# A change to a kernel

A Trainium2 kernel in Tile. Each change is traced through the code before it is run; then its result is given, and at the end why.

## The inputs

From the reference program:

~~~python
D_MODEL = 1024
BATCH = 1
SEQ = 1024
DEPTH = 1
CHUNK = 64
N_META = 16
EPS = 1e-6
POOL_GROUPS = 4
POOL_WINDOWS = (2, 4, 8, 16)
POOL_WIDTH = D_MODEL // 4
POOL_GDIM = POOL_WIDTH // POOL_GROUPS
CONV_WIDTH = D_MODEL // 4
CONV_KSIZE = 31
FOX_HEADS = 8
FOX_HEAD_DIM = 64
FOX_WIDTH = FOX_HEADS * FOX_HEAD_DIM
Q_BLOCK = 128
N_BRANCH = 3
IN_SPLITS = (POOL_WIDTH, CONV_WIDTH, CONV_WIDTH, FOX_WIDTH, FOX_WIDTH, FOX_WIDTH, FOX_HEADS, N_BRANCH * D_MODEL)
N_IN = sum(IN_SPLITS)
N_GROUPS = 4
EXPERTS_PER_GROUP = 4
N_EXPERTS = N_GROUPS * EXPERTS_PER_GROUP
TOP_K = 2
EXPERT_HIDDEN = D_MODEL // 4
kernel_name = "hybrid_pool_conv_fox_hmoe_meta"
_drawn_inputs = setup_inputs
def setup_inputs(seed: int = 0) -> dict:
    key = jax.random.key(seed)
    ks = jax.random.split(key, 32)
    f32 = jnp.float32
    nrm = lambda k, shape, s: (jax.random.normal(k, shape, f32) * s).astype(f32)
    D = D_MODEL
    return {
        "x": nrm(ks[0], (BATCH, SEQ, D), 1.0),
        "meta": nrm(ks[1], (N_META, D), 1.0),
        "norm1_g": 1.0 + nrm(ks[2], (DEPTH, D), 0.02),
        "w_in": nrm(ks[3], (DEPTH, D, N_IN), D ** -0.5),
        "b_forget": jax.random.uniform(ks[4], (DEPTH, FOX_HEADS), f32, 1.0, 6.0),
        "pool_w": nrm(ks[5], (DEPTH, POOL_GROUPS, POOL_GDIM, POOL_GDIM), POOL_GDIM ** -0.5),
        "pool_b": nrm(ks[6], (DEPTH, POOL_GROUPS, POOL_GDIM), 0.01),
        "pool_scale": 1.0 + nrm(ks[7], (DEPTH, POOL_WIDTH), 0.1),
        "conv_w": nrm(ks[8], (DEPTH, CONV_KSIZE, CONV_WIDTH), CONV_KSIZE ** -0.5),
        "conv_b": nrm(ks[9], (DEPTH, CONV_WIDTH), 0.01),
        "conv_ln_g": 1.0 + nrm(ks[10], (DEPTH, CONV_WIDTH), 0.02),
        "conv_ln_b": nrm(ks[11], (DEPTH, CONV_WIDTH), 0.01),
        "w_out_a": nrm(ks[12], (DEPTH, POOL_WIDTH, D), POOL_WIDTH ** -0.5),
        "w_out_b": nrm(ks[13], (DEPTH, CONV_WIDTH, D), CONV_WIDTH ** -0.5),
        "w_out_c": nrm(ks[14], (DEPTH, FOX_WIDTH, D), FOX_WIDTH ** -0.5),
        "w_o": nrm(ks[15], (DEPTH, D, D), D ** -0.5),
        "norm2_g": 1.0 + nrm(ks[16], (DEPTH, D), 0.02),
        "router_g": nrm(ks[17], (DEPTH, D, N_GROUPS), D ** -0.5),
        "router_g_b": nrm(ks[18], (DEPTH, N_GROUPS), 0.01),
        "router_e": nrm(ks[19], (DEPTH, D, N_EXPERTS), D ** -0.5),
        "router_e_b": nrm(ks[20], (DEPTH, N_EXPERTS), 0.01),
        "exp_w1": nrm(ks[21], (DEPTH, N_EXPERTS, D, EXPERT_HIDDEN), D ** -0.5),
        "exp_w3": nrm(ks[22], (DEPTH, N_EXPERTS, D, EXPERT_HIDDEN), D ** -0.5),
        "exp_w2": nrm(ks[23], (DEPTH, N_EXPERTS, EXPERT_HIDDEN, D), EXPERT_HIDDEN ** -0.5),
        "final_g": 1.0 + nrm(ks[24], (D,), 0.02),
    }
def setup_inputs(seed=0):
    import zlib
    import numpy as np
    out = dict(_drawn_inputs(seed))
    spreads = {}
    factors = {'norm1_g': 2.754,
     'pool_b': 23.799,
     'conv_b': 5.543,
     'conv_ln_g': 16.46,
     'conv_ln_b': 32.451,
     'router_g_b': 20.557,
     'router_e_b': 43.311,
     'final_g': 8.083,
     'norm2_g': 6.217}
    for name, (base, spread) in spreads.items():
        noise = np.random.default_rng([zlib.crc32(name.encode()), seed]).standard_normal(out[name].shape)
        drawn = base * np.exp(spread * noise) if base else spread * noise
        out[name] = __import__('jax').numpy.asarray(drawn.astype(out[name].dtype))
    for name, factor in factors.items():
        out[name] = (out[name] * factor).astype(out[name].dtype)
    return out
~~~

## The kernel

This version passes the check below. Parts that the changes do not touch are left out, as marked.

~~~python
from contextlib import ExitStack, nullcontext
import concourse.bass as bass
import concourse.tile as tile
from concourse import mybir
from concourse.masks import make_identity
F32 = mybir.dt.float32
F32R = mybir.dt.float32r
BF16 = mybir.dt.bfloat16
I32 = mybir.dt.int32
AF = mybir.ActivationFunctionType
ALU = mybir.AluOpType
AX = mybir.AxisListType
ET = mybir.EngineType
PSUM = bass.MemoryType.PSUM
DRAM = bass.MemoryType.DRAM
P = 128
D = 1024
S = 1024
M = 16
L = S + M
KT = D // P
NH = 8
HD = 64
NE = 16
FF = 256
EPS = 1e-6
NEG = -1e30
COL_A, COL_BV, COL_BG, COL_Q, COL_K, COL_V, COL_G = 0, 256, 512, 768, 1280, 1792, 2312
ABS_CHUNKS = [(0, 400), (400, 784), (784, 1040)]
REAL_CHUNKS = [(16, 528), (528, 1040)]
CAP = 1024
NDUMP = 128
NSLOT = 12
SLOT = 4192
def view(a, off, shape, dt=None):
    n = 1
    for s in shape:
        n *= s
    a = a[:, off:off + n]
    if dt is not None:
        a = a.bitcast(dt)
    if len(shape) == 2:
        a = a.rearrange("p (a b) -> p a b", b=shape[1])
    elif len(shape) == 3:
        a = a.rearrange("p (a b c) -> p a b c", b=shape[1], c=shape[2])
    return a
class Slots:
    def __init__(self, pool):
        self.pool, self.free, self.n = pool, list(range(NSLOT)), 0
    def take(self, dt=F32):
        i = self.free.pop(0)
        self.n += 1
        return Slot(self, i, self.pool.tile([P, SLOT], dt, name=f"slot{self.n}", tag=f"slot{i}"))
class Slot:
    def __init__(self, owner, i, ap, size=SLOT):
        self.owner, self.i, self.ap, self.at, self.size = owner, i, ap, 0, size
    def new(self, shape, dt=None):
        n = 1
        for s in shape:
            n *= s
        n = (n + 1) // 2 if dt == BF16 else n
        off = self.at
        self.at += (n + 7) // 8 * 8
        assert self.at <= self.size, (self.at, self.size)
        if dt == BF16:
            return self.ap[:, off:off + n].bitcast(BF16)
        return view(self.ap, off, shape, dt)
    def ring(self, n, bufs):
        return Ring([self.new([n]) for _ in range(bufs)])
    def free(self):
        self.owner.free.append(self.i)
class Ring:
    def __init__(self, bufs):
        self.b, self.i = bufs, 0
    def at(self, i, shape):
        return view(self.b[i % len(self.b)], 0, shape)
    def next(self, shape):
        self.i += 1
        return self.at(self.i - 1, shape)
class Banks:
    def __init__(self, ps, first, count, span=1):
        self.ps, self.first, self.n, self.span, self.i = ps, first, count // span, span, 0
    def next(self):
        b = self.first + (self.i % self.n) * self.span
        self.i += 1
        return self.ps[:, b:b + self.span, :] if self.span > 1 else self.ps[:, b, :]
def f32(ap):
    return ap.bitcast(F32)
def body(tc, A, out, dbg=None):
    nc = tc.nc
    sy, ac, ve, gp, pe = nc.sync, nc.scalar, nc.vector, nc.gpsimd, nc.tensor
    dbg = dbg or {}
    es = ExitStack()
    with es:
        sb = es.enter_context(tc.tile_pool(name="sb", bufs=1))
        pp = es.enter_context(tc.tile_pool(name="pp", bufs=1, space=PSUM))
        dr = es.enter_context(tc.tile_pool(name="dr", bufs=1, space=DRAM))
        ps = pp.tile([P, 8, 512], F32, name="ps")
        sl = Slots(sb)
        def small(tag, n, dt=F32):
            sl.n += 1
            return Slot(None, None, sb.tile([P, n], dt, name=f"{tag}_{sl.n}", tag=tag), n)
        dq = dr.tile([2, NH * HD, S], F32, name="dq")
        dk = dr.tile([2, NH * HD, L], F32, name="dk")
        dF = dr.tile([NH, 9 * P], F32, name="dF")
        dT = dr.tile([S + NDUMP, D], F32, name="dT")
        dH = dr.tile([S + NDUMP, D], F32, name="dH")
        dlist = dr.tile([NE * CAP, 2], F32, name="dlist")
        co = small("const", 408)
        c2 = small("c512", 512)
        ident = co.new([P])
        make_identity(nc, ident)
        identb = co.new([P], BF16)
        ve.tensor_copy(identb, ident)
        maskb = co.new([P], BF16)
        gp.memset(maskb, 0.0)
        gp.affine_select(out=maskb, in_=maskb, compare_op=ALU.is_ge, fill=NEG, base=0,
                         pattern=[[-1, P]], channel_multiplier=1)
# ... lines 119 to 124 left out
        gp.affine_select(out=tri, in_=tri, compare_op=ALU.is_ge, fill=0.0, base=0,
                         pattern=[[1, P]], channel_multiplier=-1)
# ... lines 127 to 142 left out
        def vec(nm, ct):
            c = vec_at[nm] + ct
            return cvec[:, c:c + 1]
# ... lines 146 to 149 left out
        for g in range(4):
            o = (g % 2) * 64
            sy.dma_start(poolw[o:o + 64, g // 2, o:o + 64], A["pool_w"][0][g])
        def split(raw, hi, lo, hi_eng=None, lo_eng=None):
            if hi_eng is ve or hi_eng is gp:
                hi_eng.tensor_copy(hi, raw)
            else:
                ac.copy(hi, raw)
            (lo_eng or ve).tensor_sub(lo, raw, f32(hi))
        def mm3(o, lh, ll, rh, rl):
            ops = list(zip(lh, rh)) + list(zip(lh, rl)) + list(zip(ll, rh))
            for i, (a, b) in enumerate(ops):
                pe.matmul(o, a, b, start=i == 0, stop=i == len(ops) - 1)
        def rms_stats(src, rows_, junk, st):
            ac.activation(junk, src, AF.Square, accum_out=st[:rows_, 0:1])
            ve.tensor_scalar(st[:rows_, 1:2], st[:rows_, 0:1], 1.0 / D, EPS, ALU.mult, ALU.add)
            gp.tensor_tensor(st[:rows_, 2:3], st[:rows_, 1:2], mhalf[:rows_], ALU.pow)
            return st[:rows_, 2:3]
        st = {}
# ... lines 169 to 171 left out
        gp.iota(pad_i, pattern=[[1, P]], base=S, channel_multiplier=0)
# ... lines 173 to 183 left out
        raw_r, hi_r, lo_r = (x.ring(1040, 4) for x in (s_raw, s_hi, s_lo))
        def load_unit(src, k, c, rings=None):
            rr, rh, rl = rings or (raw_r, hi_r, lo_r)
            raw = rr.next([k, c])
            sy.dma_start(raw, src)
            hi, lo = rh.next([k, c]), rl.next([k, c])
            split(raw, hi, lo)
            return hi, lo
        def win_unit(col, c=P, k0=0, k1=KT):
            return load_unit(w_in[:, k0:k1, col:col + c], k1 - k0, c)
        s_u = [sl.take(F32R) for _ in range(4)]
        u4 = [x.new([4, L]) for x in s_u]
        def UH(k):
            return u4[k // 4][:, k % 4, :]
        def UL(k):
            return u4[2 + k // 4][:, k % 4, :]
# ... lines 200 to 209 left out
        mm_bk = Banks(ps, 4, 4)
        def u_tile(src, n, col):
            xt = x_r.next([D])[:n]
            sy.dma_start(xt, src)
# ... lines 214 to 224 left out
        sig_of = {}
        def proj(w, c0, c1, m=P):
            hi, lo = w
            o = mm_bk.next()[:m, 0:c1 - c0]
            mm3(o, [hi[:, k, :] for k in range(KT)], [lo[:, k, :] for k in range(KT)],
                [UH(k)[:, c0:c1] for k in range(KT)], [UL(k)[:, c0:c1] for k in range(KT)])
            return o
        def do_bg(w, ct, ch):
            c0, c1 = ch
            if c0 == 0:
                sig_of[ct] = sg_r.next([L])
            ac.activation(sig_of[ct][:, c0:c1], proj(w, c0, c1), AF.Sigmoid)
        def do_bv(w, ct, ch):
            c0, c1 = ch
            ve.tensor_mul(glu[:, ct, M - 2 + c0:M - 2 + c1], proj(w, c0, c1), sig_of[ct][:, c0:c1])
        def do_a(w, ct, ch):
            c0, c1 = ch
            ac.copy(aT[:, ct, c0:c1], proj(w, c0, c1))
        qk_r = None
        def do_qk(w, hp, chunks, dst, scale, col0):
            for c0, c1 in chunks:
                o = proj(w, c0, c1)
                n, cs = c1 - c0, slice(c0 - col0, c1 - col0)
                hi = qk_r.next([512])[:, 0:n]
                lo = qk_r.next([512])[:, 0:n]
                ac.activation(hi, o, AF.Copy, scale=scale)
                ve.scalar_tensor_tensor(lo, o, scale, f32(hi), ALU.mult, ALU.subtract)
                gp.dma_start(dst[0, hp * P:(hp + 1) * P, cs], f32(hi))
                gp.dma_start(dst[1, hp * P:(hp + 1) * P, cs], f32(lo))
        pending = []
        def pump(n):
            for _ in range(min(n, len(pending))):
                pending.pop(0)()
# ... lines 258 to 265 left out
        for ci, ch in enumerate(ABS_CHUNKS):
# ... lines 267 to 273 left out
        def job(prep, comp):
            jobs.append((prep, comp))
        def run_jobs(js, look=2):
            prepped = {}
            for n in range(min(look, len(js))):
                prepped[n] = js[n][0]()
            for n in range(len(js)):
                if n + look < len(js):
                    prepped[n + look] = js[n + look][0]()
                js[n][1](prepped.pop(n))
        def per_chunk(fn, ct):
            def run(w):
                for ch in ABS_CHUNKS:
                    fn(w, ct, ch)
            return run
# ... lines 289 to 292 left out
        def start_b(_):
            s_x.free(), s_un.free()
            nonlocal qk_r
            s_qk, s_acc, s_ya = sl.take(F32R), sl.take(), sl.take(F32R)
            st["s_qk"], st["s_acc"], st["s_ya"] = s_qk, s_acc, s_ya
            qk_r = s_qk.ring(512, 8)
            st["acc"], st["sq"] = s_acc.new([2, S]), s_acc.new([2, S])
            st["yaT"] = s_ya.new([2, 2, S])
            queue_pool()
            queue_conv()
        job(lambda: None, start_b)
        POOL_OFF = 0
# ... lines 305 to 324 left out
            def finish(ct):
                yh, yl = st["yaT"][:, 0], st["yaT"][:, 1]
                for c in range(2):
                    o = mm_bk.next()
                    pe.matmul(o, poolw[:, ct, :], aT[:, ct, M + c * 512:M + c * 512 + 512], start=True, stop=True)
                    t = tmp_r.next([512])
                    ve.tensor_scalar(t, o, vec("pool_b", ct), vec("pool_scale", ct), ALU.add, ALU.mult)
                    split(t, yh[:, ct, c * 512:c * 512 + 512], yl[:, ct, c * 512:c * 512 + 512])
# ... lines 333 to 335 left out
        def queue_conv():
            acc = st["acc"]
            def tap(k, ct):
                src = glu[:, ct, k:k + S]
                wk = cvec[:, 31 * ct + k:31 * ct + k + 1]
                if k == 0:
                    ve.tensor_scalar(acc[:, ct, :], src, wk, vec("conv_b", ct), ALU.mult, ALU.add)
                else:
                    ve.scalar_tensor_tensor(acc[:, ct, :], src, wk, acc[:, ct, :], ALU.mult, ALU.add)
# ... lines 345 to 347 left out
            def ln_mean():
                st["s_yb"] = sl.take(F32R)
                st["ybT"] = st["s_yb"].new([2, 2, S])
                for c in range(2):
                    o = mm_bk.next()
                    cs = slice(c * 512, c * 512 + 512)
                    for ct in range(2):
                        pe.matmul(o, ones, acc[:, ct, cs], start=ct == 0, stop=ct == 1)
                    for ct in range(2):
                        ve.scalar_tensor_tensor(acc[:, ct, cs], o, -1.0 / 256, acc[:, ct, cs], ALU.mult, ALU.add)
                        ac.activation(st["sq"][:, ct, cs], acc[:, ct, cs], AF.Square)
# ... lines 359 to 373 left out
            def ln_out(ct):
                z, sq = acc[:, ct, :], st["sq"][:, ct, :]
                ve.tensor_mul(z, z, st["rs"])
                ve.tensor_scalar(z, z, vec("conv_ln_g", ct), vec("conv_ln_b", ct), ALU.mult, ALU.add)
                ac.activation(sq, z, AF.Sigmoid)
                ve.tensor_mul(sq, z, sq)
                yb = st["ybT"]
                split(sq, yb[:, 0, ct, :], yb[:, 1, ct, :])
            def ln_free():
                st["s_acc"].free(), s_glu.free()
            pending.extend([ln_mean, ln_var, lambda: ln_out(0), lambda: ln_out(1), ln_free])
        for hp in range(4):
            def kq(w, hp=hp, which=0):
                if which == 0:
                    do_qk(w, hp, ABS_CHUNKS, dk, 1.0, 0)
                else:
                    do_qk(w, hp, REAL_CHUNKS, dq, HD ** -0.5, M)
                pump(10)
            job(lambda hp=hp: win_unit(COL_K + hp * P), lambda w, hp=hp: kq(w, hp, 0))
            job(lambda hp=hp: win_unit(COL_Q + hp * P), lambda w, hp=hp: kq(w, hp, 1))
        def start_g(_):
            pump(1000)
            st["s_qk"].free()
            s_mg = [sl.take(), sl.take()]
            st["s_mg"] = s_mg
            st["mg4"] = [x.new([4, S]) for x in s_mg]
            s_mi = st["s_mi"] = sl.take()
            st["sig"], st["prd"] = s_mi.ring(512, 3), s_mi.ring(512, 3)
            s_wr = small("sm1024", 1024, F32R)
            st["wr"] = [s_mi.ring(256, 2), s_wr.ring(256, 2), s_wr.ring(256, 2)]
        def MG(dt):
            return st["mg4"][dt // 4][:, dt % 4, :]
        job(lambda: None, start_g)
        def gate(w, dt, c):
            g = proj(w, *REAL_CHUNKS[c])
            return g
        def out_unit(wname, nk, dt):
            wv = A[wname][0].rearrange("(k p) c -> p k c", p=P)
            return load_unit(wv[:, :, dt * P:(dt + 1) * P], nk, P, st["wr"])
        def branch(b, dt, w, wy, y, nk):
            yh, yl = y[:, 0], y[:, 1]
            hy, ly = wy
            for c in range(2):
                cs = slice(c * 512, c * 512 + 512)
                g = proj(w, *REAL_CHUNKS[c])
                sg = st["sig"].next([512])
                ac.activation(sg, g, AF.Sigmoid)
                o = mm_bk.next()
                mm3(o, [hy[:, k, :] for k in range(nk)], [ly[:, k, :] for k in range(nk)],
                    [yh[:, k, cs] for k in range(nk)], [yl[:, k, cs] for k in range(nk)])
                m = MG(dt)[:, cs]
                if b == 0:
                    ve.tensor_mul(m, sg, o)
                else:
                    t = st["prd"].next([512])
                    ve.tensor_mul(t, sg, o)
# ... lines 430 to 432 left out
                def comp(w, b=b, dt=dt, key=key, wn=wn):
                    branch(b, dt, w, out_unit(wn, 2, dt), st[key], 2)
                job(lambda b=b, dt=dt: win_unit(COL_G + b * D + dt * P), comp)
        def start_v(_):
            st["s_ya"].free(), st["s_yb"].free(), st["s_mi"].free()
            st["s_V"] = sl.take()
            st["V"], st["V8"] = st["s_V"].new([8, NH * HD]), small("sm1024", 1024).new([NH * HD])
            st["s_f"] = small("sm512", 512)
            st["lf"] = st["s_f"].new([NH, 9])
            gp.memset(st["lf"], 0.0)
        def VJ(j):
            return st["V"][:, j, :] if j < 8 else st["V8"]
        job(lambda: None, start_v)
        def v_half(ws, half):
            for j in range(9):
                m = min(P, L - j * P)
                o = mm_bk.next()[:m, 0:260]
                ops = []
                for kind in range(3):
                    for k in range(KT):
                        w = ws[k // 4][0 if kind != 1 else 1][:, k % 4, :]
                        u = (UL if kind == 2 else UH)(k)[:, j * P:j * P + m]
                        ops.append((u, w))
                for i, (u, w) in enumerate(ops):
                    pe.matmul(o, u, w, start=i == 0, stop=i == len(ops) - 1)
                n = 260 if half == 0 else 252
                ac.copy(VJ(j)[:m, half * 260:half * 260 + n], o[:, 0:n])
                if half:
                    ve.tensor_add(st["lf"][:m, :, j], o[:, 252:260], bfb[:m, :])
        for half in range(2):
            job(lambda half=half: (win_unit(COL_V + half * 260, 260, 0, 4), win_unit(COL_V + half * 260, 260, 4, 8)),
                lambda ws, half=half: v_half(ws, half))
        def forget(_):
            x_, t, u = (st["s_f"].new([72]) for _ in range(3))
            lf = st["lf"].rearrange("p a b -> p (a b)")
            lf3 = st["lf"]
            ve.scalar_tensor_tensor(x_, lf, -1.0, lf, ALU.mult, ALU.max)
            ac.activation(t, x_, AF.Exp, scale=-1.0)
            ac.activation(t, t, AF.Ln, bias=1.0)
            ve.scalar_tensor_tensor(u, lf, 0.0, t, ALU.min, ALU.subtract)
            u3 = u.rearrange("p (a b) -> p a b", b=9)
            gp.memset(x_, 0.0)
# ... lines 475 to 477 left out
            cum, tot = mm_bk.next()[:, 0:72], mm_bk.next()[:, 0:72]
            pe.matmul(cum, tri, x_, start=True, stop=True)
            pe.matmul(tot, ones, x_, start=True, stop=True)
            car = t.rearrange("p (a b) -> p a b", b=9)
            tot3 = tot.rearrange("p (a b) -> p a b", b=9)
            ve.memset(car[:, :, 0:1], 0.0)
            for j in range(8):
                ve.tensor_add(car[:, :, j + 1:j + 2], car[:, :, j:j + 1], tot3[:, :, j:j + 1])
            ve.scalar_tensor_tensor(u, cum, -1.0, t, ALU.mult, ALU.subtract)
            tp = mm_bk.next()[:72, 0:P]
            pe.transpose(tp, u, ident)
            fr = st["s_f"].new([P])
            ve.tensor_copy(fr[:72], tp)
            gp.dma_start(dF.rearrange("h (j c) -> (h j) c", c=P), fr[:72])
        job(lambda: None, forget)
        def start_c(_):
            st["s_gc"] = [sl.take(), sl.take()]
            st["gc4"] = [x.new([4, S]) for x in st["s_gc"]]
        def GC(dt):
            return st["gc4"][dt // 4][:, dt % 4, :]
        job(lambda: None, start_c)
        def gate_c(w, dt):
            for c in range(2):
                g = proj(w, *REAL_CHUNKS[c])
                ac.activation(GC(dt)[:, c * 512:c * 512 + 512], g, AF.Sigmoid)
        for dt in range(KT):
            job(lambda dt=dt: win_unit(COL_G + 2 * D + dt * P), lambda w, dt=dt: gate_c(w, dt))
        run_jobs(jobs)
        for x in s_u + [s_raw, s_hi, s_lo]:
            x.free()
        s_ot = [sl.take(F32R), sl.take(F32R)]
        oT = [x.new([4, S]) for x in s_ot]
        s_k1, s_k2, s_s, s_p, s_o = sl.take(F32R), sl.take(F32R), sl.take(), sl.take(), sl.take()
        stk_r = Ring(s_k1.ring(L, 4).b + s_k2.ring(L, 4).b)
        nf_r = s_s.ring(L, 2)
        s_r = Ring(s_s.ring(L, 2).b + s_p.ring(L, 1).b)
        pt_r = s_p.ring(9 * P, 2)
        on_r = s_o.ring(8 * P, 2)
        sm_r = small("sm512", 512).ring(24, 4)
        sc_bk = Banks(ps, 0, 4)
        pt_bk = Banks(ps, 4, 2)
        o_bk = Banks(ps, 6, 2)
        def chunks_of(i):
            w = P * i + M + P
            n = max(1, -(-w // 512))
            step = -(-(w // n + 1) // 2) * 2 if n > 1 else max(w, 256)
            cs, c = [], 0
            while c < w:
                e = min(c + step, max(w, 256))
                cs.append((c, e))
                c = e
            return w, cs
        def load_head(h):
            q, kh, kl = (stk_r.next([L]) for _ in range(3))
            hs = slice(h * HD, (h + 1) * HD)
            for part in range(2):
                p_ = slice(part * 64, part * 64 + 64)
                sy.dma_start(f32(q[p_, 0:S]), dq[part, hs, :])
                sy.dma_start(f32(kh[p_]), dk[0, hs, :])
                sy.dma_start(f32(kl[p_]), dk[1, hs, :])
            nf = nf_r.next([L])
            sy.dma_start(nf, dF[h, 0:L].partition_broadcast(P))
            return q, kh, kl, nf, sm_r.next([24])
        flip = [0]
        def evac(dst, src):
            flip[0] ^= 1
            if flip[0]:
                ve.tensor_copy(dst, src)
            else:
                ac.copy(dst, src)
        def s1(hd, i):
            q, kh, kl, nf, sm = hd
            w, cs = chunks_of(i)
            s = s_r.next([L])
            mn = sm[:, i:i + 1]
            for ci, (c0, c1) in enumerate(cs):
                o = sc_bk.next()
                last = c1 >= w
                e = min(c1, w)
                pe.matmul(o[:, 0:c1 - c0], q[:, i * P:(i + 1) * P], kh[:, c0:c1], start=True, stop=False)
                pe.matmul(o[:, 0:c1 - c0], q[:, i * P:(i + 1) * P], kl[:, c0:c1], start=False, stop=not last)
                if last:
                    pe.matmul(o[:, e - P - c0:e - c0], identb, maskb, start=False, stop=True)
                ve.tensor_tensor_reduce(out=s[:, c0:e], in0=o[:, 0:e - c0], in1=nf[:, c0:e], scale=-1.0,
                                        scalar=3.0e38 if ci == 0 else mn, op0=ALU.add, op1=ALU.min, accum_out=mn)
            ac.activation(s[:, 0:w], s[:, 0:w], AF.Exp, bias=mn, scale=-1.0, accum_out=sm[:, 8 + i:9 + i])
            return s
        def s2(s, i):
            pt = pt_r.next([9, P])
            for b0 in range(0, i + 2, 4):
                nb = min(4, i + 1 - b0)
                tp = pt_bk.next().rearrange("p (a b) -> p a b", b=P)
                for b in range(nb):
                    pe.transpose(tp[:, b, :], s[:, (b0 + b) * P:(b0 + b + 1) * P], ident)
                if nb > 0:
                    evac(pt[:, b0:b0 + nb, :], tp[:, 0:nb, :])
                if b0 + 4 > i + 1:
                    nb = max(nb, 0)
                    pe.transpose(tp[:M, nb, :], s[:, (i + 1) * P:(i + 1) * P + M], ident)
                    evac(pt[:M, i + 1, :], tp[:M, nb, :])
            return pt
        def s3(pt, o, h, i):
            for b in range(i + 2):
                m = P if b <= i else M
                pe.matmul(o[:, i * HD:(i + 1) * HD], pt[:m, b, :], VJ(b)[:m, h * HD:(h + 1) * HD],
                          start=b == 0, stop=b == i + 1)
        def head_end(hd, o, h):
            sm = hd[4]
            ve.reciprocal(sm[:, 16:24], sm[:, 8:16])
            if h % 2 == 0:
                st["on"] = on_r.next([8, P])
            on = st["on"]
            ve.tensor_mul(on[:, :, (h % 2) * HD:(h % 2) * HD + HD],
                          o.rearrange("p (a b) -> p a b", b=HD),
                          sm[:, 16:24].unsqueeze(2).to_broadcast([P, 8, HD]))
            if h % 2 == 1:
                for half in range(2):
                    tp = pt_bk.next().rearrange("p (a b) -> p a b", b=P)
                    for t in range(4):
                        pe.transpose(tp[:, t, :], on[:, half * 4 + t, :], ident)
                    hs = slice(half * 512, half * 512 + 512)
                    hi = oT[0][:, h // 2, hs]
                    tpf = tp.rearrange("p a b -> p (a b)")
                    ac.copy(hi, tpf)
                    ve.tensor_sub(oT[1][:, h // 2, hs], tpf, f32(hi))
        steps = [(h, i) for h in range(NH) for i in range(8)]
        heads, obank, sbuf, ptbuf = {}, {}, {}, {}
        heads[0] = load_head(0)
        for n in range(len(steps) + 3):
            if n < len(steps):
                h, i = steps[n]
                if i == 0 and h + 1 < NH:
                    heads[h + 1] = load_head(h + 1)
                sbuf[n] = s1(heads[h], i)
            if 0 <= n - 1 < len(steps):
                h, i = steps[n - 1]
                ptbuf[n - 1] = s2(sbuf.pop(n - 1), i)
            if 0 <= n - 2 < len(steps):
                h, i = steps[n - 2]
                if i == 0:
                    obank[h] = o_bk.next()
                s3(ptbuf.pop(n - 2), obank[h], h, i)
                if i == 7:
                    head_end(heads.pop(h), obank.pop(h), h)
        for x in (s_k1, s_k2, s_s, s_p, s_o, st["s_V"]):
            x.free()
        s_wo = [sl.take(F32R) for _ in range(4)]
        wo4 = [x.new([4, D]) for x in s_wo]
        def WO(part, k):
            return wo4[2 * part + k // 4][:, k % 4, :]
        s_y1, s_y2 = sl.take(), sl.take(F32R)
        raw_r = s_y1.ring(D, 2)
        prd = s_y1.ring(512, 2)
        st["wr"] = [s_y1.ring(512, 2), s_y2.ring(512, 3), s_y2.ring(512, 3)]
        mm_bk = Banks(ps, 0, 8)
        w_o = A["w_o"][0].rearrange("(k p) c -> p k c", p=P)
        def yc_job(w, dt):
            raw = raw_r.next([D])
            sy.dma_start(raw, w_o[:, dt, :])
            split(raw, WO(0, dt), WO(1, dt))
            hy, ly = w
            for c in range(2):
                cs = slice(c * 512, c * 512 + 512)
                o = mm_bk.next()
                mm3(o, [hy[:, k, :] for k in range(4)], [ly[:, k, :] for k in range(4)],
                    [oT[0][:, k, cs] for k in range(4)], [oT[1][:, k, cs] for k in range(4)])
                t = prd.next([512])
                ve.tensor_mul(t, GC(dt)[:, cs], o)
                m = MG(dt)[:, cs]
                gp.tensor_add(m, m, t)
        run_jobs([(lambda dt=dt: out_unit("w_out_c", 4, dt), lambda w, dt=dt: yc_job(w, dt)) for dt in range(KT)])
        for x in s_ot + st["s_gc"] + [s_y1, s_y2]:
            x.free()
        moe_and_out(tc, nc, A, out, dbg, sl, small, ps, ident, ones, split, mm3, rms_stats, st, WO, s_wo, st_r,
                    dT, dH, dlist)
def moe_and_out(tc, nc, A, out, dbg, sl, small, ps, ident, ones, split, mm3, rms_stats, st, WO, s_wo, st_r,
                dT, dH, dlist):
    sy, ac, ve, gp, pe = nc.sync, nc.scalar, nc.vector, nc.gpsimd, nc.tensor
    x2 = A["x"][0]
    s_w = []
    s_rw = sl.take()
    raw_free = s_rw.ring(D, 3).b
    tt_r = s_rw.ring(KT * P, 1)
    w13, w2 = [], []
    def weight_slots(n13, n2):
        for _ in range(n13):
            pair = sl.take(F32R), sl.take(F32R)
            s_w.extend(pair)
            w13.append([x.new([KT, 512]) for x in pair])
        for _ in range(n2):
            x = sl.take(F32R)
            s_w.append(x)
            w2.append([x.new([2, D]), x.new([2, D])])
    def pieces13(e):
        for half, nm in enumerate(("exp_w1", "exp_w3")):
            src = A[nm][0, e].rearrange("(k p) c -> p k c", p=P)
            fs = slice(half * FF, half * FF + FF)
            for q in range(2):
                ks = slice(q * 4, q * 4 + 4)
                yield [4, FF], src[:, ks, :], lambda ks=ks, fs=fs: [w[:, ks, fs] for w in w13[e % 3]]
    def pieces2(e):
        src = A["exp_w2"][0, e].rearrange("(k p) c -> p k c", p=P)
        for k in range(2):
            yield [D], src[:, k, :], lambda k=k: [w[:, k, :] for w in w2[e % 2]]
    def all_units():
        yield from pieces13(0)
        yield from pieces2(0)
        yield from pieces13(1)
        for e in range(NE - 1):
            if e + 2 < NE:
                yield from pieces13(e + 2)
            yield from pieces2(e + 1)
    unit_src, loaded = enumerate(all_units()), []
    def feed(most=8):
        while raw_free and most:
            nxt_ = next(unit_src, None)
            if nxt_ is None:
                return
            n, (shape, src, parts) = nxt_
            buf = raw_free.pop(0)
            raw = view(buf, 0, shape)
            sy.dma_start(raw, src)
            loaded.append((buf, lambda raw=raw, parts=parts, n=n: split(
                raw, *parts(), ve if n % 6 == 1 else ac, gp if n % 5 in (1, 3) else ve)))
            most -= 1
    def unit():
        buf, fn = loaded.pop(0)
        fn()
        raw_free.append(buf)
        feed(1)
    weight_slots(1, 1)
    s_m, s_xt = sl.take(F32R), sl.take()
    mh_r, ml_r = s_m.ring(KT * P, 2), s_m.ring(KT * P, 2)
    x_r, t_r = s_xt.ring(D, 2), s_xt.ring(D, 2)
    rt_r = small("sm512", 512).ring(128, 3)
    c3, ls = small("c512", 512), small("lists", 2 * P + 96)
    g2 = small("sm1024", 1024).new([D])
# ... lines 715 to 724 left out
    gp.affine_select(out=ltb, in_=ltb, compare_op=ALU.is_gt, fill=0.0, base=0, pattern=[[1, P]], channel_multiplier=-1)
# ... lines 726 to 736 left out
    gp.iota(tid_i, pattern=[[P, 8]], base=0, channel_multiplier=1)
    ve.tensor_copy(tid, tid_i)
    dl3 = dlist.rearrange("(a p) c -> a (p c)", p=P)
    wo_bk = Banks(ps, 0, 4, 2)
    tr_bk = Banks(ps, 4, 2)
    sm_bk = Banks(ps, 6, 2)
    def p4_tile(i):
        ts = slice(i * P, (i + 1) * P)
        xt = x_r.next([D])
        sy.dma_start(xt, x2[ts, :])
        mh, ml = mh_r.next([KT, P]), ml_r.next([KT, P])
        for q in range(2):
            ks = slice(q * 4, q * 4 + 4)
            split(mg4[q][:, :, ts], mh[:, ks, :], ml[:, ks, :])
        o = wo_bk.next()
        for c in range(2):
            cs = slice(c * 512, c * 512 + 512)
            mm3(o[:, c, :], [mh[:, k, :] for k in range(KT)], [ml[:, k, :] for k in range(KT)],
                [WO(0, k)[:, cs] for k in range(KT)], [WO(1, k)[:, cs] for k in range(KT)])
        h2 = xt
        ve.tensor_add(h2, o.rearrange("p a b -> p (a b)"), xt)
# ... lines 758 to 763 left out
    def logits(t):
        tt = tt_r.next([KT, P])
        for half in range(2):
            tp = tr_bk.next().rearrange("p (a b) -> p a b", b=P)
            for k in range(4):
                kk = half * 4 + k
                pe.transpose(tp[:, k, :], t[:, kk * P:(kk + 1) * P], ident)
            if half:
                ve.tensor_copy(tt[:, 4:8, :], tp)
            else:
                ac.copy(tt[:, 0:4, :], tp)
        o = sm_bk.next()[:, 0:20]
        for k in range(KT):
            pe.matmul(o, tt[:, k, :], rw[:, k, :], start=k == 0, stop=k == KT - 1)
        return o
    def first_max(vals, mx, one, tmp, tmp1):
        ve.tensor_reduce(mx, vals, AX.X, ALU.max)
        ve.scalar_tensor_tensor(tmp, vals, mx, w4, ALU.is_equal, ALU.mult)
        ve.tensor_reduce(tmp1, tmp, AX.X, ALU.max)
        ve.tensor_scalar(one, tmp, tmp1, None, ALU.is_equal)
    def route(i, o):
# ... lines 785 to 856 left out
    for part, dst in ((0, lid), (1, lwt)):
        tp = tr_bk.next()[:, 0:P]
# ... lines 859 to 877 left out
    def gather(x, idx):
        gp.indirect_dma_start(out=x, out_offset=None, in_=dT, in_offset=bass.IndirectOffsetOnAxis(ap=idx, axis=0))
        return x
    def xt_stage(x, buf):
        xh, xl = buf
        for half in range(2):
            tp = xt_bk.next().rearrange("p (a b) -> p a b", b=P)
            for k in range(4):
                kk = half * 4 + k
                pe.transpose(tp[:, k, :], x[:, kk * P:(kk + 1) * P], ident)
            ks = slice(half * 4, half * 4 + 4)
            ac.copy(xh[:, ks, :], tp)
            ve.tensor_sub(xl[:, ks, :], tp, f32(xh[:, ks, :]))
    def h_stage(xp, w, n):
        xh, xl = xp
        o = h_bk[n]
        mm3(o, [xh[:, k, :] for k in range(KT)], [xl[:, k, :] for k in range(KT)],
            [w[0][:, k, :] for k in range(KT)], [w[1][:, k, :] for k in range(KT)])
        return o
    def silu(o, sg):
        ac.activation(sg, o[:, 0:FF], AF.Sigmoid)
        ve.tensor_mul(sg, sg, o[:, 0:FF])
        ve.tensor_mul(sg, sg, o[:, FF:2 * FF])
    def ht_stage(hh, n):
        ht = ht_r.at(n, [2, 2, P])
        tp = ht_bk[n][:, 0:2 * P].rearrange("p (a b) -> p a b", b=P)
        for k in range(2):
            pe.transpose(tp[:, k, :], hh[:, k * P:(k + 1) * P], ident)
        ac.copy(ht[:, 0], tp)
        ve.tensor_sub(ht[:, 1], tp, f32(ht[:, 0]))
        return ht
    def y_stage(ht, w):
        wh, wl = w
        os_ = []
        for c in range(2):
            o = y_bk.next()
            os_.append(o)
            cs = slice(c * 512, c * 512 + 512)
            mm3(o, [ht[:, 0, k, :] for k in range(2)], [ht[:, 1, k, :] for k in range(2)],
                [wh[:, k, cs] for k in range(2)], [wl[:, k, cs] for k in range(2)])
        return os_
    def y_out(os_, idx, wt):
        y = y_r.next([D])
        for c in range(2):
            cs = slice(c * 512, c * 512 + 512)
            if c:
                ve.tensor_scalar(y[:, cs], os_[c], wt, None, ALU.mult)
            else:
                ac.activation(y[:, cs], os_[c], AF.Copy, scale=wt)
        gp.indirect_dma_start(out=dH, out_offset=bass.IndirectOffsetOnAxis(ap=idx, axis=0), in_=y, in_offset=None,
                              compute_op=ALU.add)
    def slot(e, j):
        n = e * 8 + j
        return lid[:, n:n + 1], lwt[:, n:n + 1]
    n_of, n_pool = {}, {}
    pd = [(ls.new([1], I32), ls.new([1])) for _ in range(2)]
    def load_count(e):
        n_of[e] = nc.values_load(cnt[0:1, e:e + 1], min_val=0, max_val=CAP)
        n_pool[e] = nc.values_load(cnt[0:1, e:e + 1], engines=[ET.Pool], min_val=0, max_val=CAP)
    def set_pend(e, j):
        idx, wt = slot(e, j)
        ve.tensor_copy(pd[e % 2][0], idx)
        ve.tensor_copy(pd[e % 2][1], wt)
    def get(e, j):
        gather(xg_at(e, j), slot(e, j)[0])
    def xg_at(e, j):
        return xg_r.at(2 * min(j, 1) + e % 2, [D])
    def xp_at(i):
        return tuple(view(b_, 0, [KT, P]) for b_ in xp_r[i].b)
    def hh_at(i):
        return sg_r.at(i, [FF])
    def follow(e):
        hh, xp = hh_at((e + 1) % 2), xp_at(e % 2)
        ht = ht_stage(hh, 1)
        xt_stage(xg_at(e, 1), xp)
        y_out(y_stage(ht, w2[e % 2]), *pd[e % 2])
        silu(h_stage(xp, w13[e % 3], 2), hh)
# ... lines 955 to 1000 left out
    s1, s2, s3 = sl.take(), sl.take(), sl.take()
# ... lines 1002 to 1011 left out
_INS = ["x", "meta", "norm1_g", "w_in", "b_forget", "pool_w", "pool_b", "pool_scale", "conv_w", "conv_b",
        "conv_ln_g", "conv_ln_b", "w_out_a", "w_out_b", "w_out_c", "w_o", "norm2_g", "router_g", "router_g_b",
        "router_e", "router_e_b", "exp_w1", "exp_w3", "exp_w2", "final_g"]
_OUTS = [((1, 1024, 1024), "float32")]
def kernel(**inputs):
# ... lines 1017 to 1021 left out
    for name in _INS:
        a = _np.ascontiguousarray(inputs[name])
        arrays[f"in_{name}_dram"] = a
        args[name] = nc.dram_tensor(f"in_{name}_dram", a.shape, mybir.dt.from_np(a.dtype), kind="ExternalInput").ap()
    outs = []
    for i, (shape, dtype) in enumerate(_OUTS):
        dt = mybir.dt.from_np(_np.dtype(dtype))
        outs.append(nc.dram_tensor(f"out_{i}_dram", shape, dt, kind="ExternalOutput").ap())
# ... lines 1030 to 1034 left out
~~~

## The check

Each version is built for the chip and then run in the instruction-level simulator with its race detector on. The run must end, and the outputs must be finite and agree with the reference within bounds. A version can fail by a data race, a semaphore race, a deadlock, NaN or inf, wrong values, a read of memory that it has not written, or a refusal by the build. The simulator fills memory that was never written with NaN and refuses most reads of bytes that still belong to an earlier tile. Tile gives a tile its slot at its first write; tiles of one tag take their slots in the order in which the code first writes them, while other ready work may be reordered; a deadlock over slots is found when the kernel is built.

## Change 1, to the kernel above

~~~diff
--- before.py
+++ after.py
@@ -505,28 +505,32 @@
         run_jobs(jobs)
         for x in s_u + [s_raw, s_hi, s_lo]:
             x.free()
-        s_ot = [sl.take(F32R), sl.take(F32R)]
-        oT = [x.new([4, S]) for x in s_ot]
-        s_k1, s_k2, s_s, s_p, s_o = sl.take(F32R), sl.take(F32R), sl.take(), sl.take(), sl.take()
-        stk_r = Ring(s_k1.ring(L, 4).b + s_k2.ring(L, 4).b)
-        nf_r = s_s.ring(L, 2)
-        s_r = Ring(s_s.ring(L, 2).b + s_p.ring(L, 1).b)
-        pt_r = s_p.ring(9 * P, 2)
-        on_r = s_o.ring(8 * P, 2)
+        s_vo = [sl.take(F32R), sl.take(F32R)]
+        vo = [x.new([2, 2, 8 * P]) for x in s_vo]
+        s_k1, s_k2, s_k3, s_s, s_o = sl.take(F32R), sl.take(F32R), sl.take(F32R), sl.take(), sl.take()
+        stk_r = Ring(s_k1.ring(L, 3).b + s_k2.ring(L, 3).b)
+        v8 = s_k3.new([2, NH * HD])
+        pts = s_k1.ring(4 * P, 2).b + s_k2.ring(4 * P, 2).b + s_k3.ring(4 * P, 6).b
+        ph_r, pl_r = Ring(pts[0::2]), Ring(pts[1::2])
+        s_r = Ring([s_s.new([8 * P]), s_s.new([9 * P]), s_s.new([8 * P]), s_o.new([8 * P])])
+        nf_r = s_o.ring(L, 2)
+        on = s_o.new([8, P])
         sm_r = small("sm512", 512).ring(24, 4)
-        sc_bk = Banks(ps, 0, 4)
-        pt_bk = Banks(ps, 4, 2)
-        o_bk = Banks(ps, 6, 2)
-        def chunks_of(i):
-            w = P * i + M + P
-            n = max(1, -(-w // 512))
-            step = -(-(w // n + 1) // 2) * 2 if n > 1 else max(w, 256)
-            cs, c = [], 0
-            while c < w:
-                e = min(c + step, max(w, 256))
-                cs.append((c, e))
-                c = e
-            return w, cs
+        pt_bk = Banks(ps, 4, 3)
+        o_bank = ps[:, 7, :]
+        gp.memset(v8, 0.0)
+        def oT(part, hp):
+            return vo[hp // 2][:, part, hp % 2, :]
+        def v_split(hp):
+            c = slice(hp * P, hp * P + P)
+            hi, lo = (oT(part, hp).rearrange("p (a b) -> p a b", b=P) for part in range(2))
+            split(st["V"][:, :, c], hi, lo, lo_eng=gp)
+            split(st["V8"][:M, c], v8[:M, 0, c], v8[:M, 1, c], lo_eng=gp)
+        def v_of(part, h, b):
+            if b == 8:
+                return v8[:, part, h * HD:h * HD + HD]
+            o = b * P + (h % 2) * HD
+            return oT(part, h // 2)[:, o:o + HD]
         def load_head(h):
             q, kh, kl = (stk_r.next([L]) for _ in range(3))
             hs = slice(h * HD, (h + 1) * HD)
@@ -538,88 +542,92 @@
             nf = nf_r.next([L])
             sy.dma_start(nf, dF[h, 0:L].partition_broadcast(P))
             return q, kh, kl, nf, sm_r.next([24])
-        flip = [0]
-        def evac(dst, src):
-            flip[0] ^= 1
-            if flip[0]:
-                ve.tensor_copy(dst, src)
-            else:
-                ac.copy(dst, src)
-        def s1(hd, i):
-            q, kh, kl, nf, sm = hd
-            w, cs = chunks_of(i)
-            s = s_r.next([L])
-            mn = sm[:, i:i + 1]
-            for ci, (c0, c1) in enumerate(cs):
-                o = sc_bk.next()
-                last = c1 >= w
-                e = min(c1, w)
-                pe.matmul(o[:, 0:c1 - c0], q[:, i * P:(i + 1) * P], kh[:, c0:c1], start=True, stop=False)
-                pe.matmul(o[:, 0:c1 - c0], q[:, i * P:(i + 1) * P], kl[:, c0:c1], start=False, stop=not last)
-                if last:
-                    pe.matmul(o[:, e - P - c0:e - c0], identb, maskb, start=False, stop=True)
-                ve.tensor_tensor_reduce(out=s[:, c0:e], in0=o[:, 0:e - c0], in1=nf[:, c0:e], scale=-1.0,
-                                        scalar=3.0e38 if ci == 0 else mn, op0=ALU.add, op1=ALU.min, accum_out=mn)
-            ac.activation(s[:, 0:w], s[:, 0:w], AF.Exp, bias=mn, scale=-1.0, accum_out=sm[:, 8 + i:9 + i])
-            return s
-        def s2(s, i):
-            pt = pt_r.next([9, P])
+        ORDER = [0, 7, 1, 6, 2, 5, 3, 4]
+        SC_BANK = [3, 0, 3, 0, 2, 0, 2, 0]
+        def s1(n):
+            h, at = divmod(n, 8)
+            i = ORDER[at]
+            q, kh, kl, nf, sm = heads[h]
+            w = P * i + M + P
+            s = s_r.b[n % 4]
+            gp.memset(s[:, w:(i + 2) * P], 0.0)
+            nb = -(-w // 512)
+            b0 = SC_BANK[at]
+            o = ps[:, b0:b0 + nb, :].rearrange("p a b -> p (a b)")
+            for c in range(nb):
+                c0, c1 = c * 512, min(c * 512 + 512, w)
+                m0 = max(c0, w - P)
+                pe.matmul(o[:, c0:c1], q[:, i * P:(i + 1) * P], kh[:, c0:c1], start=True, stop=False)
+                pe.matmul(o[:, c0:c1], q[:, i * P:(i + 1) * P], kl[:, c0:c1], start=False, stop=m0 >= c1)
+                if m0 < c1:
+                    pe.matmul(o[:, m0:c1], identb, maskb[:, m0 - w + P:c1 - w + P], start=False, stop=True)
+            ve.tensor_tensor_reduce(out=s[:, 0:w], in0=o[:, 0:w], in1=nf[:, 0:w], scale=-1.0,
+                                    scalar=3.0e38, op0=ALU.add, op1=ALU.min, accum_out=sm[:, at:at + 1])
+        def s1_exp(n):
+            h, at = divmod(n, 8)
+            w = P * ORDER[at] + M + P
+            s, sm = s_r.b[n % 4], heads[h][4]
+            ac.activation(s[:, 0:w], s[:, 0:w], AF.Exp, bias=sm[:, at:at + 1], scale=-1.0,
+                          accum_out=sm[:, 8 + at:9 + at])
+        def s2(n):
+            i = ORDER[n % 8]
+            s, pt = s_r.b[n % 4], []
             for b0 in range(0, i + 2, 4):
-                nb = min(4, i + 1 - b0)
-                tp = pt_bk.next().rearrange("p (a b) -> p a b", b=P)
+                nb = min(4, i + 2 - b0)
+                tp = pt_bk.next()
                 for b in range(nb):
-                    pe.transpose(tp[:, b, :], s[:, (b0 + b) * P:(b0 + b + 1) * P], ident)
-                if nb > 0:
-                    evac(pt[:, b0:b0 + nb, :], tp[:, 0:nb, :])
-                if b0 + 4 > i + 1:
-                    nb = max(nb, 0)
-                    pe.transpose(tp[:M, nb, :], s[:, (i + 1) * P:(i + 1) * P + M], ident)
-                    evac(pt[:M, i + 1, :], tp[:M, nb, :])
+                    pe.transpose(tp[:, b * P:(b + 1) * P], s[:, (b0 + b) * P:(b0 + b + 1) * P], ident)
+                hi, lo = ph_r.next([4 * P]), pl_r.next([4 * P])
+                split(tp[:, 0:nb * P], hi[:, 0:nb * P], lo[:, 0:nb * P])
+                pt.append((hi, lo))
             return pt
-        def s3(pt, o, h, i):
-            for b in range(i + 2):
-                m = P if b <= i else M
-                pe.matmul(o[:, i * HD:(i + 1) * HD], pt[:m, b, :], VJ(b)[:m, h * HD:(h + 1) * HD],
-                          start=b == 0, stop=b == i + 1)
-        def head_end(hd, o, h):
-            sm = hd[4]
-            ve.reciprocal(sm[:, 16:24], sm[:, 8:16])
-            if h % 2 == 0:
-                st["on"] = on_r.next([8, P])
-            on = st["on"]
-            ve.tensor_mul(on[:, :, (h % 2) * HD:(h % 2) * HD + HD],
-                          o.rearrange("p (a b) -> p a b", b=HD),
-                          sm[:, 16:24].unsqueeze(2).to_broadcast([P, 8, HD]))
-            if h % 2 == 1:
-                for half in range(2):
-                    tp = pt_bk.next().rearrange("p (a b) -> p a b", b=P)
-                    for t in range(4):
-                        pe.transpose(tp[:, t, :], on[:, half * 4 + t, :], ident)
-                    hs = slice(half * 512, half * 512 + 512)
-                    hi = oT[0][:, h // 2, hs]
-                    tpf = tp.rearrange("p a b -> p (a b)")
-                    ac.copy(hi, tpf)
-                    ve.tensor_sub(oT[1][:, h // 2, hs], tpf, f32(hi))
-        steps = [(h, i) for h in range(NH) for i in range(8)]
-        heads, obank, sbuf, ptbuf = {}, {}, {}, {}
+        def s3(n, pt):
+            h, at = divmod(n, 8)
+            nb = ORDER[at] + 2
+            o = o_bank[:, at * HD:(at + 1) * HD]
+            for b in range(nb):
+                hi, lo = (x[:, (b % 4) * P:(b % 4) * P + P] for x in pt[b // 4])
+                pe.matmul(o, hi, v_of(0, h, b), start=b == 0, stop=False)
+                pe.matmul(o, hi, v_of(1, h, b), start=False, stop=False)
+                pe.matmul(o, lo, v_of(0, h, b), start=False, stop=b == nb - 1)
+        def part_end(h, half):
+            sm = heads[h][4]
+            a = half * 4
+            ve.reciprocal(sm[:, 16 + a:20 + a], sm[:, 8 + a:12 + a])
+            ve.tensor_mul(on[:, a:a + 4, (h % 2) * HD:(h % 2) * HD + HD],
+                          o_bank[:, a * HD:(a + 4) * HD].rearrange("p (a b) -> p a b", b=HD),
+                          sm[:, 16 + a:20 + a].unsqueeze(2).to_broadcast([P, 4, HD]))
+        def pair_end(hp):
+            for half in range(2):
+                tp = pt_bk.next()
+                for t in range(4):
+                    pe.transpose(tp[:, t * P:(t + 1) * P], on[:, ORDER.index(half * 4 + t), :], ident)
+                hs = slice(half * 512, half * 512 + 512)
+                split(tp, oT(0, hp)[:, hs], oT(1, hp)[:, hs])
+        heads, ptbuf = {}, {}
         heads[0] = load_head(0)
-        for n in range(len(steps) + 3):
-            if n < len(steps):
-                h, i = steps[n]
-                if i == 0 and h + 1 < NH:
+        for hp in range(4):
+            v_split(hp)
+        NS = NH * 8
+        LAG = 2
+        for n in range(NS + LAG + 2):
+            if n < NS:
+                h, at = divmod(n, 8)
+                if at == 0 and h + 1 < NH:
                     heads[h + 1] = load_head(h + 1)
-                sbuf[n] = s1(heads[h], i)
-            if 0 <= n - 1 < len(steps):
-                h, i = steps[n - 1]
-                ptbuf[n - 1] = s2(sbuf.pop(n - 1), i)
-            if 0 <= n - 2 < len(steps):
-                h, i = steps[n - 2]
-                if i == 0:
-                    obank[h] = o_bk.next()
-                s3(ptbuf.pop(n - 2), obank[h], h, i)
-                if i == 7:
-                    head_end(heads.pop(h), obank.pop(h), h)
-        for x in (s_k1, s_k2, s_s, s_p, s_o, st["s_V"]):
+                s1(n)
+            if 0 <= n - LAG < NS:
+                ptbuf[n - LAG] = s2(n - LAG)
+            if n < NS:
+                s1_exp(n)
+            m = n - LAG - 1
+            if 0 <= m < NS:
+                s3(m, ptbuf.pop(m))
+                if m % 4 == 3:
+                    part_end(m // 8, m // 4 % 2)
+                if m % 16 == 15:
+                    pair_end(m // 16)
+        for x in (s_k1, s_k2, s_k3, s_s, s_o, st["s_V"]):
             x.free()
         s_wo = [sl.take(F32R) for _ in range(4)]
         wo4 = [x.new([4, D]) for x in s_wo]
@@ -640,13 +648,13 @@
                 cs = slice(c * 512, c * 512 + 512)
                 o = mm_bk.next()
                 mm3(o, [hy[:, k, :] for k in range(4)], [ly[:, k, :] for k in range(4)],
-                    [oT[0][:, k, cs] for k in range(4)], [oT[1][:, k, cs] for k in range(4)])
+                    [oT(0, k)[:, cs] for k in range(4)], [oT(1, k)[:, cs] for k in range(4)])
                 t = prd.next([512])
                 ve.tensor_mul(t, GC(dt)[:, cs], o)
                 m = MG(dt)[:, cs]
                 gp.tensor_add(m, m, t)
         run_jobs([(lambda dt=dt: out_unit("w_out_c", 4, dt), lambda w, dt=dt: yc_job(w, dt)) for dt in range(KT)])
-        for x in s_ot + st["s_gc"] + [s_y1, s_y2]:
+        for x in s_vo + st["s_gc"] + [s_y1, s_y2]:
             x.free()
         moe_and_out(tc, nc, A, out, dbg, sl, small, ps, ident, ones, split, mm3, rms_stats, st, WO, s_wo, st_r,
                     dT, dH, dlist)
~~~

### Trace

1. Hunks in order.
- Allocation: `s_vo` (2 slots, `vo` [2,2,1024]) replaces `s_ot`; `s_k3` (F32R) replaces `s_p`; new `v8`, `pts`, `ph_r`, `pl_r`; `s_r` has 4 buffers; one `on`; `pt_bk` is banks 4-6; `o_bank` is bank 7; `gp.memset(v8)`; `oT`, `v_split`, `v_of` added.
- `s1`: block order `ORDER`, score banks `SC_BANK`, `gp.memset` of the tail of `s`, one reduce over several banks, the mask split by chunk; `s1_exp` is separate.
- `s2`: full 128-wide transposes, `split` into hi/lo; `s3`: three matmuls a block into bank 7; `part_end`, `pair_end`; loop with `LAG = 2`.
- `yc_job` reads `oT(part, k)`; `s_vo` is freed.

2. Slot space, limit `SLOT` 4192 words; seven slots are taken, as before.
- `s_vo`: 4096.
- `s_k1`, `s_k2`: 3×1040 + 2×512 = 4144.
- `s_k3`: 1024 + 6×512 = 4096.
- `s_s`: 1024 + 1152 + 1024 = 3200.
- `s_o`: 1024 + 2×1040 + 1024 = 4128.
The assert in `Slot.new` holds for each.

3. Do the `s` buffers fit `(i + 2) * P`? `s_r.b[n % 4]` with n = 8h + at, so the buffer is at % 4.
- Buffer 0 (1024): at 0, 4 give i = 0, 2; 512 needed.
- Buffer 1 (1152): at 1, 5 give i = 7, 5; 9×128 = 1152 needed, exact.
- Buffer 2 (1024): i = 1, 3; 640.
- Buffer 3 (1024): i = 6, 4; 8×128 = 1024, exact.
`s1(n)` and `s1_exp(n)` write buffer n % 4, `s2(n)` is traced at trip n+2, and `s1(n+4)` comes later. The tail w..(i+2)·128 is 112 columns, zeroed on each trip, so every transposed column has a writer.

4. Score banks, w = 128i + 144, nb = ceil(w/512).
- at 0: w 144, bank 3. at 1: w 1040, banks 0-2. at 2: w 272, bank 3. at 3: w 912, banks 0-1.
- at 4: w 400, bank 2. at 5: w 784, banks 0-1. at 6: w 528, banks 2-3. at 7: w 656, banks 0-1.
All stay below bank 4. Each matmul writes c0:c1 inside one 512-column bank. The reduce reads `o[:, 0:w]`, all written by the `start=True` matmuls, with `o` its only PSUM input. The Trainium skill, "Advanced Engine Details and Errata", states that trn2 can read several PSUM banks in one instruction.

5. Is the mask still aligned when it straddles a bank? i = 7: w − P = 912. Chunk 0: m0 = 912 ≥ 512, no mask, `stop` on the `kl` matmul. Chunk 1: columns 912:1024 with `maskb[:, 0:112]`. Chunk 2: m0 = 1024, columns 1024:1040 with `maskb[:, 112:128]`. i = 3: w − P = 400; 400:512 with 0:112, then 512:528 with 112:128. i = 0: 16:144 with 0:128. Each mask matmul adds onto columns whose bits its own chunk's first matmul set in that bank. The mask column equals the key column minus (w − P), which is causal for query row p at key 128i + 16 + p.

6. Narrow and odd widths for F32R matmuls? The old `max(w, 256)` padding is gone; widths are now 144, 272, 400, 512, 16, all even, and `s3` has N = 64. The Trainium skill does not say that a minimum width applies. Reads of `kh[:, c0:c1]` end at 1040 = L.

7. `gp.memset(v8, 0.0)` on an F32R view. GpSimd writes SBUF, which is legal. Whether the builder accepts a float32r memset is not shown; the Trainium skill does not say, so this stays an open risk of refusal, not a finding. The memset gives rows 16:128 their zeros; `v_split` then writes `v8[:M, part, c]` from `st["V8"][:M]`, the rows `v_half` wrote at j = 8 (m = 16). `split(..., lo_eng=gp)` has SBUF operands only, all starting at partition 0. The PSUM-source `split` in `s2` and `pair_end` uses the defaults `ac` and `ve`, with one PSUM input.

8. Value of the last key block. For i < 7, block i+1 holds 16 real probabilities and 112 zeros; after the transpose, rows 16:128 are zero and multiply finite V rows of block i+1 ≤ 7. For i = 7, `b == 8` selects `v8`, zero times zero in rows 16:128. `v_of` offset b·128 + (h%2)·64 matches `v_split`'s layout [block, 128 columns of pair hp]. No NaN enters.

9. hi/lo rings: five buffers each (`pts` has 10 distinct entries). Groups per step, ceil((i+2)/4): at 0..7 give 1, 3, 1, 2, 1, 2, 2, 2. In trip n, `s2(n−2)` is traced before `s3(n−3)`, so two consecutive steps are live: the largest sums are 1+3 = 4, 3+1 = 4, 2+2 = 4, and 2+1 across heads. Four is within five, so no buffer is overwritten before `s3` reads it.

10. Bank 7 shared by all heads. `s3(m)` runs a whole group at columns at·64; its `start=True` clears bits, not data, per the Trainium skill, "PSUM — Partial Sum Buffer", and the earlier groups are finished. m = 3: `part_end(0, 0)` reads columns 0:256; m = 7: `part_end(0, 1)` reads 256:512; `s3(8)` rewrites 0:64 afterwards. VectorE reads against TensorE writes in bank 7 lie within the one tile `ps`, where Tile serializes same-bank pairs of engines.

11. `sm` indexing is by `at` throughout: columns at, 8+at, 16+at. `part_end(h, 0)` at trip 8h+6 needs `s1_exp` of 8h..8h+3, already traced. The `sm_r` ring of 4 is reused by head h+4, loaded at trip 8h+24, long after trip 8h+10.

12. Head rings. `load_head(h+1)` at trip 8h takes the `stk_r` and `nf_r` buffers of head h−1, whose last reader `s1(8h−1)` is already traced.

13. V overwritten by outputs. `pair_end(hp)` follows `s3(16hp+15)`, the last reader of pair hp's V, and writes only `oT(·, hp)`. `on` is read there at m = 15, and rewritten first at m = 19. `ORDER.index(block)` returns the `at` row holding that block, so token order is restored: block 7 comes from row 1. Last trip: n = 67 gives m = 64, skipped; m = 63 at n = 66 runs `pair_end(3)`. `yc_job` reads all four written pairs.

14. The change has no hand-written waits; Tile orders these accesses from trace order. `forget` and `branch` are partly left out and untouched.

15. Weighing. No fault follows from the printed lines: space, banks, rings and indices all close. The riskiest new access is the reuse of `ph_r`/`pl_r`, closed by five buffers against four live groups, then the read of `v8` rows 16:128, closed by `gp.memset(v8, 0.0)`. The residual risk is a builder refusal over float32r operands. The forecast is a pass.

Verdict before the run: it passes the check (chance of passing: 71 in 100).

### Result

The version was refused by the build.

~~~text
AssertionError: memset: ap has dtype dt.float32r, which MEMSET cannot write (the compiler back end fails NEFF generation with NCC_IXCG864, an ISA check); memset a float32 bitcast of the access pattern instead, ap.bitcast(dt.float32), which fills it with the constant's float32 bits (a float32r matmul truncates the low 12 mantissa bits of whatever the tile holds)
  line 1039, in kernel: body(tc, args, outs[0][0])
  line 521, in body: gp.memset(v8, 0.0)
~~~

## Trying a fix

Step 7 left this open as a possible refusal: `s_k3` is taken as F32R, so `v8` is `dt.float32r`, which `gp.memset(v8, 0.0)` at line 521 cannot write. The fill must go through the file's `f32` helper; the other printed memset that the change adds, on `s`, already writes a float32 buffer.

~~~diff
--- before.py
+++ after.py
@@ -519,5 +519,5 @@
         pt_bk = Banks(ps, 4, 3)
         o_bank = ps[:, 7, :]
-        gp.memset(v8, 0.0)
+        gp.memset(f32(v8), 0.0)
         def oT(part, hp):
             return vo[hp // 2][:, part, hp % 2, :]
~~~

The memset now sees a float32 access pattern over the same 1024 words, and a zero has the same bits in both types. Rows 16 to 127 of both parts of `v8` are still written before `v_split` and `s3`, and no space or bank moves. The residual risk is a second fault behind the first, in the multi-bank reduce or the narrow float32r matmuls, since the build stopped before them. Chance of passing: 80 in 100.

The patched version passed the check.

The run confirms the cause: with that one fill bitcast, the build goes through and the outputs agree with the reference. The multi-bank reduce and the narrow float32r matmuls feared in the forecast drew no objection from the check; the patched version was not run on a chip. It cures the fault: the same words still receive zero. It gives up nothing, and no other printed memset needs the mend.

## Why change 1 failed

The rule: MEMSET cannot write an operand of dtype float32r; the message's cure, used here, is to address the bytes through a float32 bitcast. It comes from the build's message, which cites an ISA check. Before the change, dtype protected the printed memsets: `maskb` is a BF16 view, while `st["lf"]`, `x_` and `car` lie in `small("sm512", 512)`, which defaults to F32.

On a chip. The build refuses this version, so no program exists and nothing reaches a chip.

The trace in hindsight. Step 7 stood on the failing line and left it open: "this stays an open risk of refusal, not a finding". It checked the engine and the memory ("GpSimd writes SBUF, which is legal") and raised the float32r dtype, but did not settle whether MEMSET can write it. Step 15 then used the same line as a closer, "closed by `gp.memset(v8, 0.0)`", and forecast a pass with the refusal as residual risk. Its sentence "No fault follows from the printed lines" was false, since the refused line is printed in the diff.

The printed code showed the dtype through `sl.take(F32R)` and gave two signs. No printed memset of the passing kernel has a float32r operand, and the new `gp.memset(s[:, w:(i + 2) * P], 0.0)` is on F32 slots. In `load_head`, the DMA fills of F32R buffers go through `f32(...)`. An unproven operand type met at build time should have ranked above the later checks.

The deciding counts in steps 2, 3, 5 and 9 recount correctly, and the patched version passes with them unchanged.

To carry over. When a change adds a memset, or changes the dtype of a tile that one writes, follow the operand's dtype back through the view helpers to the tile's allocation; the builder refuses an operand that is still float32r at the memset, and a float32 bitcast of it, as the message puts it, is a cure.
